# A change to a kernel

A Trainium2 kernel in raw Bass. Each change is traced through the code before it is run; then its result is given, and at the end why.

## The inputs

From the reference program:

~~~python
D_MODEL = 1024
BATCH = 1
SEQ = 256
DEPTH = 2
DEC_BATCH = 1
DEC_SEQ = 32
PAST_LEN = 512
CHUNK = 64
HEAD_DIM = 64
A_HEADS = 4
IDX_HEADS = 8
IDX_DIM = 32
TOPK_MAX = 256
B_GROUPS = 4
B_CHUNK = 128
C_HEADS = 4
D_HEADS = 4
BRANCH_WIDTH = 4 * HEAD_DIM
N_BRANCH = 4
D_FF = 2816
CONV_W = 3
Q_BLOCK = 128
ROPE_THETA = 10000.0
EPS = 1e-6
F_BIAS_INIT = 2.0
IN_SIZES = (A_HEADS * HEAD_DIM, A_HEADS * HEAD_DIM, A_HEADS * HEAD_DIM,
            IDX_HEADS * IDX_DIM, IDX_DIM, IDX_HEADS,
            B_GROUPS * HEAD_DIM, B_GROUPS * HEAD_DIM,
            C_HEADS * HEAD_DIM, C_HEADS * HEAD_DIM, C_HEADS * HEAD_DIM, C_HEADS,
            D_HEADS * HEAD_DIM, D_HEADS * HEAD_DIM, D_HEADS * HEAD_DIM)
IN_COLS = sum(IN_SIZES)
kernel_name = 'hybrid_streaming_encoder_step'
~~~

The reference program's inputs, by name, type and shape:

~~~text
x_prompt: float32 [1, 256, 1024]
x_sample: float32 [1, 32, 1024]
cache_a_k: float32 [2, 1, 512, 4, 64]
cache_a_v: float32 [2, 1, 512, 4, 64]
cache_a_kidx: float32 [2, 1, 512, 32]
cache_c_k: float32 [2, 1, 512, 4, 64]
cache_c_v: float32 [2, 1, 512, 4, 64]
cache_c_logf: float32 [2, 1, 512, 4]
cache_d_k: float32 [2, 1, 512, 4, 64]
cache_d_v: float32 [2, 1, 512, 4, 64]
state_ffn_conv: float32 [2, 1, 2, 5632]
c_prompt: float32 [1, 1024]
c_sample: float32 [1, 1024]
norm1_g: float32 [2, 1024]
norm2_g: float32 [2, 1024]
w_mod: float32 [2, 1024, 6144]
b_mod: float32 [2, 6144]
w_in: float32 [2, 1024, 3116]
f_bias: float32 [2, 4]
lnv_g: float32 [2, 256]
lnv_b: float32 [2, 256]
w_spatial: float32 [2, 4, 128, 128]
b_spatial: float32 [2, 4, 128]
w_branch: float32 [2, 4, 256, 1024]
w_gate: float32 [2, 1024, 4096]
b_gate: float32 [2, 4096]
w_out: float32 [2, 1024, 1024]
w_up: float32 [2, 1024, 5632]
w_conv: float32 [2, 3, 5632]
b_conv: float32 [2, 5632]
w_down: float32 [2, 2816, 1024]
final_g: float32 [1024]
~~~

## The kernel

This version passes the check below. Parts that the changes do not touch are left out, as marked.

~~~python
from contextlib import ExitStack
import concourse.bass as bass
from concourse import mybir
F32 = mybir.dt.float32
F32R = mybir.dt.float32r
ALU = mybir.AluOpType
ACT = mybir.ActivationFunctionType
X = mybir.AxisListType.X
P = 128
DM = 1024
DEPTH = 2
TP, TS = 256, 32
T = TP + TS
PAST = 512
HD = 64
NH = 4
IH = 8
IDX = 32
FF = 2816
KT = DM // P
FT = FF // P
SEL_P = (TP // 4) // 8
SEL_S = ((PAST + TS) // 4) // 8
EPS = 1e-6
MASKED = -1e30
INADMISSIBLE = -1e38
# ... lines 27 to 36 stand in the diff
F_AT, W_AT = 64, 96
PIECE = 1024
NMOD = 48
MOD_A = 16
MOD_A_PAIRS, MOD_PAIRS = MOD_A // 2, NMOD // 2
MOD_B_PAIRS = MOD_PAIRS - MOD_A_PAIRS
MOD_BLOCKS = NMOD // 4
Q_IN, Q_GATE, Q_BRANCH, Q_OUT, Q_UP = 0, 26, 58, 66, 74
Q_DOWN = Q_UP + 2 * FT
S_OUT, S_UP, S_DOWN = Q_OUT - 1, Q_UP - 1, Q_DOWN - 1
DOWN_SPLIT = (8, 7, 7)
BR_BANKS = (2, 3, 4, 6, 7)
IN_CHUNKS = ((0, 1), (1, 3), (3, 5), (5, 7), (7, 8), (8, 8))
UP_CHUNKS = ((0, 2), (2, 5), (5, 8))
BRANCHES = (1, 3, 2, 0)
NB = len(BRANCHES)
LATE = KT * (NB - 2) + 5
TILES = [("in", t) for t in range(NIN) if t != AKI]
for _b in range(NB):
    for _m in range(KT):
        TILES.append(("gate", _b, _m))
        if _b == NB - 1 and _m >= 4:
            TILES += [("branch", _g // KT, _g % KT) for _g in range(LATE - 1 + 3 * (_m - 4), LATE - 1 + 3 * (_m - 3))]
        elif _b:
            TILES.append(("branch", _b - 1, _m))
def late(tile):
    return KT * tile[1] + tile[2] - LATE if tile[0] == "branch" else -1
CHUNK0, TURN0 = [0], [0]
for _t in TILES:
    CHUNK0.append(CHUNK0[-1] + (2 if _t[0] == "branch" else KT))
# ... lines 67 to 82 left out
def parts_of(q):
    if q >= S_OUT:
        return [(("piece", NMOD + q + 1), 0, KT, 0)]
    if TILES[q] == ("in", MISC):
        return [(("half", AKI), 0, 0, 0), (("half", MISC), 0, 0, 1)]
# ... lines 88 to 111 left out
EARLY_CONST = C_QS + 32
C_PA, C_PI, C_ADM, C_CAUSAL, C_STRICT, C_STRICT1, C_SPAT, C_NTRI, C_NONE, C_REP = (EARLY_CONST + P * i for i in range(10))
C_COSA = C_REP + P
C_SINA, C_COSI, C_SINI = C_COSA + T, C_COSA + 2 * T, C_COSA + 3 * T
C_NEW = C_COSA + 4 * T
# ... lines 117 to 119 left out
NCONST = C_HALF + 2
# ... lines 121 to 133 left out
def encoder(nc, x_fm, mod_first, mod_vecs, c_fm, stream, vecs, consts, final_g, keys_t, vals, kidx_t, logf_past, w_sp_t,
            y_fm, o_proj, o_ki, o_vb, o_logf, o_conv):
    with ExitStack() as ctx:
# ... lines 137 to 152 left out
        cst, _, _ = place("cst", [P, NCONST], F32)
# ... lines 154 to 160 left out
        proj, proj_at, proj_n = place("proj", [P, NIN, T], F32)
# ... lines 162 to 185 left out
        scr = scratch("scr", [P, 2, T])
# ... lines 187 to 216 left out
        ps = ctx.enter_context(nc.psum_tensor("ps", [P, 8, 512], F32))
# ... lines 218 to 251 left out
        x_scaled = signal("x_scaled", 2 * KT)
        h_scaled = signal("h_scaled", 2 * KT)
# ... lines 254 to 260 left out
        swapped = signal("swapped", 7)
        roped = signal("roped", 7)
        w_turned = signal("w_turned", 1)
        ki_turned = signal("ki_turned", 1)
        ki_spread = signal("ki_spread", 1)
# ... lines 266 to 333 left out
        start_at.update(mod_read=MOD_A_PAIRS, rows_taken=1, rows_turned=1, mod_ready=1)
        settled = sem("settled")
        def upto(l, signal, k=None):
            n = per_layer[signal.name]
            return l * n + ((n if k is None else k) + start_at.get(signal.name, 0))
# ... lines 339 to 365 left out
        def _(sp):
# ... lines 367 to 373 left out
            sp.dma_start(cst[:, 0:EARLY_CONST], consts[:, 0:EARLY_CONST]).then_inc(start_loaded, 16)
            sp.dma_start(mvec[:], mod_vecs[:, 0:DEPTH * NMV]).then_inc(start_loaded, 16)
            load_first(8, MOD_A)
            for l in range(DEPTH):
                def load_piece(q):
# ... lines 379 to 381 left out
                    for tile, a, e, c in parts_of(q):
# ... lines 383 to 387 left out
                        elif tile[0] == "branch":
# ... lines 389 to 397 left out
                if l == 0:
                    sp.dma_start(cst[:, EARLY_CONST:], consts[:, EARLY_CONST:]).then_inc(consts_loaded, 16)
# ... lines 400 to 417 left out
                stores = dict(enumerate((AK, AV, CK, CV, DK, DV)))
                first_store = piece_at(33) + 6
                for q in range(RING, S_OUT):
# ... lines 421 to 439 left out
                    if q == first_store:
                        sp.wait_ge(roped, upto(l, roped))
                        sp.wait_ge(ki_spread, upto(l, ki_spread))
# ... lines 443 to 445 left out
                        sp.dma_start(o_ki[l], proj[0:IDX, AKI, :]).then_inc(proj_stored, 16)
                        sp.dma_start(o_vb[l, 0], proj[:, BV, TP:T]).then_inc(proj_stored, 16)
                        sp.dma_start(o_vb[l, 1], proj[:, BV + 1, TP:T]).then_inc(proj_stored, 16)
                        sp.dma_start(o_logf[l], lf[0:NH, :]).then_inc(proj_stored, 16)
                    if 0 <= q - first_store < 6:
                        t = stores[q - first_store]
                        sp.dma_start(o_proj[l, q - first_store], proj[:, t:t + 2, :]).then_inc(proj_stored, 16)
# ... lines 453 to 500 left out
        def _(pe):
            mm = nc.tensor.matmul
            ident = cst[:, C_ID:C_ID + P]
# ... lines 504 to 519 left out
            def sum_squares(l, n):
                pe.wait_ge(squares_added, upto(l, squares_added, (n - 1) * KT))
                mm(ps[:, 7, 0:T], cst[:, C_ONE:C_ONE + P], work[:, 0, :], start=True, stop=True).then_inc(sums_ready, 1)
# ... lines 523 to 530 left out
            for l in range(DEPTH):
# ... lines 532 to 544 left out
                        mm(out, whi[:, slot, a:b], high, start=(i == 0 and wcols[2]), stop=False)
                        mm(out, whi[:, slot, a:b], low, start=False, stop=False)
                        last = mm(out, wlo[:, slot, a:b], high, start=False, stop=(i == n - 1 and wcols[3]))
                    return last
                h_terms = [(k, hh[:, k, 0:T], hl[:, k, 0:T]) for k in range(KT)]
                up_terms = [(k, oh[:, k, :], ol[:, k, :]) for k in range(KT)]
                merged_terms = [(k, oh[:, c, 0:T], ol[:, c, 0:T]) for k, c in enumerate(MERGED_AT)]
                u_terms = {1: [(k, oh[:, k, :], ol[:, k, :]) for k in range(KT)],
                           2: [(k, hh[:, k, :], hl[:, k, :]) for k in range(KT)]}
                def first_tile(out, slot, n):
                    product(out, slot, (1, 0, True, False), u_terms[n][0:4], ul_ready, (n - 2) * KT)
                    sum_squares(l, n)
                    return product(out, slot, (1, 0, False, True), u_terms[n][4:KT], ul_ready, (n - 2) * KT + 4)
                def mixer_tile(n, out, terms, ready=None):
                    for i, (high, low) in enumerate(terms):
                        q, c = divmod(CHUNK0[n] + i, KT)
                        if i == 0 or c == 0:
                            pe.wait_ge(lo_ready, upto(l, lo_ready, q + 1))
                        if ready is not None:
                            pe.wait_ge(ready, upto(l, ready, i + 1))
                        slot, w = slot_for(l, q), slice(c * P, (c + 1) * P)
                        mm(out, whi[:, slot, w], high, start=(i == 0), stop=False)
                        mm(out, whi[:, slot, w], low, start=False, stop=False)
                        last = mm(out, wlo[:, slot, w], high, start=False, stop=(i == len(terms) - 1))
                    last.then_inc(piece_done, 1)
                pe.wait_ge(mod_ready, upto(l, mod_ready, 0))
                pe.sem_inc(settled, 1)
                def swap(n):
                    t = ROPED[n]
                    if l + n == 0:
# ... lines 575 to 583 stand in the diff
                    perm = C_PI if n < ROPED_EARLY else C_PA
                    if t == AKI:
                        mm(ps[0:IDX, SWAP_BANK[n], 0:T], cst[0:IDX, perm:perm + IDX], proj[0:IDX, MISC, :], start=True,
                           stop=True).then_inc(swapped, 1)
                        return
                    mm(ps[:, SWAP_BANK[n], 0:T], cst[:, perm:perm + P], proj[:, t, :], start=True, stop=True).then_inc(swapped, 1)
                def index_dots(n):
                    c, h = n // IH, n % IH
# ... lines 592 to 597 stand in the diff
                       proj[r:r + 32, AKI, 0:(c + 1) * P], start=True, stop=True).then_inc(dots, 1)
                def sample_dots(j):
                    if j == 0:
                        pe.wait_ge(scored, upto(l, scored, 2 * IH))
                        pe.wait_ge(kix_loaded, upto(l, kix_loaded))
                    else:
                        pe.wait_ge(relued, upto(l, relued, 2 * IH + 1))
                    for r in range(0, P, TS):
                        mm(ps[r:r + TS, 2, :], proj[r:r + TS, AQI + j, TP:T], kix[r:r + TS, :], start=True, stop=True,
                           skip_group_check=True)
                    for r in range(0, P, TS):
                        i = mm(ps[r:r + TS, 3, 0:TS], proj[r:r + TS, AQI + j, TP:T], proj[r:r + TS, AKI, TP:T], start=True,
                               stop=True, skip_group_check=True)
                    i.then_inc(dots, 1)
                def sum_sample_dots():
                    pe.wait_ge(w_stacked, upto(l, w_stacked))
                    pe.wait_ge(relued, upto(l, relued))
                    for j in range(2):
                        mm(ps[0:TS, 2, :], w_rows[:, j, :], positive[:, j, 0:PAST], start=(j == 0), stop=(j == 1))
                        i = mm(ps[0:TS, 3, 0:TS], w_rows[:, j, :], positive[:, j, PAST:], start=(j == 0), stop=(j == 1))
                    i.then_inc(dots_summed, 1)
                def turn_rows(t, sample_bank, turned_to):
                    for c, (a, n) in enumerate(((0, P), (P, P), (TP, TS))):
                        for j in range(2):
                            o = ps[:, 4, c * 256 + j * P:c * 256 + (j + 1) * P] if c < 2 else ps[0:n, sample_bank, j * P:(j + 1) * P]
                            i = turn(o, proj[:, t + j, a:a + n])
                    i.then_inc(turned_to, 1)
                def b_mean():
                    pe.wait_ge(w_stacked, upto(l, w_stacked))
                    pe.wait_ge(gelued, upto(l, gelued))
                    for j in range(2):
                        i = mm(ps[:, 7, 0:T], cst[:, C_ONE:C_ONE + P], proj[:, BV + j, :], start=(j == 0), stop=(j == 1))
                    i.then_inc(mean_ready, 1)
                def b_var():
                    pe.wait_ge(centred_squared, upto(l, centred_squared))
                    for j in range(2):
                        i = mm(ps[:, 7, 0:T], cst[:, C_ONE:C_ONE + P], scr[:, j, :], start=(j == 0), stop=(j == 1))
# ... lines 635 to 644 left out
                def d_scores(j):
                    if j:
                        pe.wait_ge(wt_ready, upto(l, wt_ready, 2))
                    k, q = proj[:, DK + j, :], proj[:, DQ + j, :]
                    pair = ((2, slice(0, 64)), (3, slice(64, P)))
# ... lines 650 to 660 left out
                def d_log_weights(h):
                    z, b = 2 + h % 2, h % 2
                    pe.wait_ge(keep_ready, upto(l, keep_ready, h + 1))
                    ntri, nones = cst[:, C_NTRI:C_NTRI + P], cst[:, C_NONE:C_NONE + P]
# ... lines 665 to 672 left out
                def d_values(j):
                    pe.wait_ge(wt_ready, upto(l, wt_ready, 2 * j + 2))
                    pair = [(64 * b, b, slice((2 * j + b) * 64, (2 * j + b + 1) * 64)) for b in range(2)]
# ... lines 676 to 688 left out
                def prompt_logits(n, c, q_t, k_t):
# ... lines 690 to 692 left out
                    for j in range(2):
                        for b in range(2):
                            r = 64 * b
                            i = mm(ps[:, 2 + b, j * nk:(j + 1) * nk], proj[r:r + 64, q_t + j, c * P:(c + 1) * P],
                                   proj[r:r + 64, k_t + j, 0:nk], start=(j == 0), stop=(n == 1), skip_group_check=True)
# ... lines 698 to 703 left out
                def sample_logits(n, k_t):
# ... lines 705 to 709 left out
                    else:
# ... lines 711 to 713 left out
                        rep = cst[0:TS, C_REP:C_REP + P]
# ... lines 715 to 718 left out
                    for h in range(NH):
                        i = mm(ps[TS * h:TS * (h + 1), 3, 0:TS], queries[:, h, :], proj[:, k_t + h // 2, TP:T], start=(n == 0),
# ... lines 721 to 739 left out
                def values(n, u):
# ... lines 741 to 745 left out
                    for j in (u - 1,) if u in (1, 2) else range(2):
                        pair = []
                        for b in range(2):
                            r, h = 64 * b, 2 * j + b
                            pair.append((b, ps[r:r + 64, 6 + j, :], slice(h * 64, (h + 1) * 64), slice(h * TS, (h + 1) * TS)))
# ... lines 751 to 753 left out
                        elif u < 3:
# ... lines 755 to 765 left out
                def attend(n, k, q_t, k_t, v_t):
                    if k == 0:
                        pe.wait_ge(probs_tok, upto(l, probs_tok, 4 * n))
                        pe.wait_ge(roped, upto(l, roped))
# ... lines 770 to 792 left out
                def branch_tile(q):
# ... lines 794 to 799 left out
                    elif j == 0:
                        pe.wait_ge(ol_ready, upto(l, ol_ready))
                    elif j - len(BR_BANKS) >= 3:
                        pe.wait_ge(merged_l, upto(l, merged_l, j - len(BR_BANKS) - 2))
                    elif j >= len(BR_BANKS):
# ... lines 805 to 807 left out
                for q, tile in enumerate(TILES):
# ... lines 809 to 811 left out
                        continue
                    t = slot_of(tile)
                    if l == 0 and t == 1:
                        continue
                    if l == 0 and t == 0:
                        pe.wait_ge(lo_ready, upto(l, lo_ready, 2))
                        for b in range(2):
                            pe.wait_ge(bank_free[b], taken(l, 0))
                        for k, high, low in h_terms:
                            pe.wait_ge(hl_ready, upto(l, hl_ready, k + 1))
                            for b in range(2):
                                i = product(ps[:, b, 0:T], b, (1, 0, k == 0, k == KT - 1), [(k, high, low)])
                                if k == KT - 1:
                                    i.then_inc(piece_done, 1)
                        continue
                    if l and q < NI:
                        pe.wait_ge(lo_ready, upto(l, lo_ready, q + 1))
                        pe.wait_ge(bank_free[q % 2], taken(l, q // 2))
                        o = ps[:, q % 2, 0:CC]
                        if t == 0:
                            i = first_tile(o, slot_for(l, q), 1)
                        else:
                            i = product(o, slot_for(l, q), (1, 0, True, True), u_terms[1])
                        i.then_inc(piece_done, 1)
                    else:
                        pe.wait_ge(bank_free[TURN0[q] % 2], taken(l, TURN0[q] // 2))
                        mixer_tile(q, ps[:, TURN0[q] % 2, 0:T], [(hh[:, k, 0:T], hl[:, k, 0:T]) for k in range(KT)],
                                   hl_ready if l and q == NI else None)
                    if TILES[q + 1:q + 2] and TILES[q + 1][0] == "branch" and late(TILES[q + 1]) < 0:
                        branch_tile(q + 1)
# ... lines 842 to 855 stand in the diff
                    if t == 8:
                        pe.wait_ge(w_read, upto(l, w_read))
                        mm(ps[:, 7, 32:32 + IH], cst[0:TS, C_REP:C_REP + P], small[0:TS, 32:40], start=True, stop=True).then_inc(w_spread, 1)
                    if t in (12, 14):
                        sample_dots((t - 12) // 2)
                    if t == 16:
                        sum_sample_dots()
                    if t == 10:
                        b_mean()
                    if t == 12:
                        b_var()
                    if t == 16:
                        pe.wait_ge(vb_ready, upto(l, vb_ready))
                        pe.wait_ge(scored, upto(l, scored, 2 * IH))
                        turn_rows(BV, 7, vb_turned)
                    if t == 18:
                        b_spatial()
                    if t == 19:
                        pe.wait_ge(scored, upto(l, scored))
                        pe.wait_ge(bank_free[0], taken(l, NIN // 2 - 5))
                        pe.wait_ge(bank_free[1], taken(l, NIN // 2 - 5))
                        pe.sem_inc(settled, 1)
                        turn_rows(DV, 3, v_turned)
                    if t == 20:
                        pe.wait_ge(kv_d_loaded, upto(l, kv_d_loaded))
                        pe.wait_ge(v_tok, upto(l, v_tok, 1))
                        d_scores(0)
                    if t == 21:
                        pe.wait_ge(ol_ready, upto(l, ol_ready, 2))
                        pe.wait_ge(v_tok, upto(l, v_tok, 1))
                        for h in range(NH):
                            j, r = h // 2, 64 * (h % 2)
                            i = mm(ps[0:TS, 6 + h % 2, j * TS:(j + 1) * TS], proj[r:r + 64, DK + j, TP:T],
                                   proj[r:r + 64, DQ + j, TP:T], start=(j == 0), stop=True, skip_group_check=True)
                        i.then_inc(znew_ready, 1)
                    if t == 23:
                        pe.wait_ge(znew_keep, upto(l, znew_keep))
                        for b in range(2):
                            i = mm(ps[0:TS, 6 + b, 0:2 * TS], cst[0:TS, C_NTRI:C_NTRI + TS], d_new[:, 0, b * 64:(b + 1) * 64],
# ... lines 895 to 910 left out
                    if 42 <= t < 52:
                        attend(1, t - 42, AQ, AK, AV)
# ... lines 913 to 974 left out
            mm(ps[:, 7, 0:T], cst[:, C_ONE:C_ONE + P], work[:, 0, :], start=True, stop=False)
            pe.wait_ge(squared, upto(DEPTH, squared, 0))
            mm(ps[:, 7, 0:T], cst[:, C_ONE:C_ONE + P], work[:, KT - 1, :], start=False, stop=True).then_inc(sums_ready, 1)
        @block.scalar
        def _(act):
            A = nc.scalar.activation
            eps = cst[:, C_EPS:C_EPS + 1]
# ... lines 982 to 991 left out
            for l in range(DEPTH):
                def in_order(ins, at=0):
                    count[0] += 1
                    ins.then_inc(act_own, 1)
                    act.wait_ge(act_own, count[0] + at)
# ... lines 997 to 1024 left out
                def root(n):
                    act.wait_ge(sums_ready, upto(l, sums_ready, n))
                    in_order(A(rstd[:], ps[:, 7, 0:T], ACT.Ln, scale=1.0 / DM, bias=eps))
# ... lines 1028 to 1033 left out
                def take_scaled(q):
                    t = TILES[q][1]
                    act.wait_ge(in_scaled, upto(l - 1, in_scaled, q + 1))
                    for g, (a, b, c) in enumerate(((0, TP, 0), (TP, T, TP + 2))):
                        i = A(proj[:, t, a:b], ps[:, q % 2, c:c + b - a], ACT.Identity, scale=cst[:, C_QS + t:C_QS + t + 1],
# ... lines 1039 to 1054 left out
                def take_proj(q, t, bank):
                    act.wait_ge(piece_done, upto(l, piece_done, q + 1))
                    A(proj[:, t, :], ps[:, bank, 0:T], ACT.Copy, scale=cst[:, C_QS + t:C_QS + t + 1]).then_inc(bank_free[bank], 1)
                def take_gate(q, b, m):
# ... lines 1059 to 1062 left out
                    elif g >= GB:
# ... lines 1064 to 1079 left out
                def soft_log(out, in_, logged):
                    in_order(A(out, in_, ACT.Abs))
                    in_order(A(out, out, ACT.Exp, scale=-1.0))
# ... lines 1083 to 1121 left out
                def attend(n, k, q_t):
                    if k == 1:
# ... lines 1124 to 1129 left out
                        if n:
                            act.wait_ge(roped, upto(l, roped))
                        for b in range(2):
                            i = A(queries[:, b:NH:2, :], proj[:, q_t:q_t + 2, TP:T], ACT.Copy, scale=cst[:, C_HALF + b:C_HALF + b + 1])
# ... lines 1134 to 1153 left out
                for q, tile in enumerate(TILES):
# ... lines 1155 to 1169 left out
                    if t == 8:
                        for i in range(2):
                            act.wait_ge(bank_free[i], taken(l, (in_no(BV + 2) + 1 - i) // 2))
                        A(proj[:, BU:BU + 4, :], proj[:, BU:BU + 4, :], ACT.Gelu_apprx_tanh).then_inc(gelued, 1)
                        exp_and_log()
                    if t == 12:
                        act.wait_ge(centred, upto(l, centred))
                        A(scr[:], proj[:, BV:BV + 2, :], ACT.Square).then_inc(centred_squared, 1)
                    if t == 13:
                        act.wait_ge(var_ready, upto(l, var_ready))
                        in_order(A(rstd[:], ps[:, 7, 0:T], ACT.Ln, scale=1.0 / 256, bias=eps))
                        A(rstd[:], rstd[:], ACT.Exp, scale=-0.5).then_inc(b_guess, 1)
                    if t == 14:
# ... lines 1183 to 1185 left out
                        in_order(A(fx, fl8[0:8, 1, :], ACT.Abs, bias=vec[0:8, V_FB:V_FB + 1]))
                        in_order(A(fx, fx, ACT.Exp, scale=-1.0))
# ... lines 1188 to 1223 left out
                    if 42 < t <= 52:
                        attend(1, t - 42, AQ)
# ... lines 1226 to 1256 left out
                def up_tile(p, odd, g, r):
                    u = 2 * odd + g
                    at = (lambda base: bass.ds(p + base, 1)) if not isinstance(p, int) else \
                        (lambda base: slice(p + base, p + base + 1))
# ... lines 1261 to 1306 left out
                def square_down(m):
# ... lines 1308 to 1310 left out
                    else:
                        in_order(A(x[:, m, :], x[:, m, :], ACT.Copy, scale=fg[:, m:m + 1]))
# ... lines 1313 to 1323 left out
        def _(dve):
# ... lines 1325 to 1328 left out
            V.tensor_scalar(cs, cs, 1.0, None, ALU.add).then_inc(c_ready, 1)
# ... lines 1330 to 1333 left out
            def newton(link, n):
                y, v = rstd[:], ps[:, 7, 0:T]
                link(V.scalar_tensor_tensor(v, v, n * EPS, y, ALU.add, ALU.mult))
                link(V.scalar_tensor_tensor(v, v, -0.5 / n, y, ALU.mult, ALU.mult))
                link(V.scalar_tensor_tensor(y, v, 1.5, y, ALU.add, ALU.mult))
            def add_square(l, n, k):
# ... lines 1340 to 1346 left out
                V.tensor_tensor(work[:, 0, :] if k == last else ps[:, 7, 0:T], ps[:, 7, 0:T], work[:, k, :],
                                ALU.add).then_inc(squares_added, 1)
# ... lines 1349 to 1351 left out
            def mod_add(bank, turned_rows, m0, blocks, at):
                dve.wait_ge(rows_turned, turned_rows)
                for m in range(4):
                    tiles = slice(m0 + m, m0 + 4 * blocks, 4)
                    i = V.tensor_tensor(mod[:, tiles, :],
                                        ps[:, bank, m * 32:m * 32 + 2 * blocks].rearrange("p (j g) -> p j g", g=2),
                                        mvec[:, at + m:at + 4 * blocks:4].unsqueeze(2).broadcast_to([P, blocks, 2]), ALU.add)
                i.then_inc(mod_ready, 1)
            def norm_scale(link, n, scale_at, g_at):
                link(V.tensor_scalar(norm_a[:, n], mod[:, scale_at:scale_at + KT, :], 1.0, None, ALU.add))
                link(V.tensor_tensor(norm_a[:, n], norm_a[:, n], mvec[:, g_at].unsqueeze(2).broadcast_to([P, KT, 2]), ALU.mult))
            dve.wait_ge(start_loaded, 16 * 2)
            quarter = lambda g: cst[:, C_ID + 32 * g:C_ID + 32 * g + 32]
            V.tensor_tensor(sel[:], quarter(0), quarter(1), ALU.add).then_inc(c_ready, 1)
            for g in (2, 3):
                dve.wait_ge(c_ready, g + 2)
                V.tensor_tensor(sel[:], sel[:], quarter(g), ALU.add).then_inc(c_ready, 1)
            V.tensor_reduce(quarters[:], cst[:, C_ID:C_ID + P].rearrange("p (g n) -> p g n", g=4), X, ALU.add).then_inc(c_ready, 1)
# ... lines 1370 to 1387 left out
            norm_scale(first_link, 0, KT, slice(M_G1, M_G1 + KT))
            count = [0]
            for l in range(DEPTH):
                def in_order(ins, at=0):
                    count[0] += 1
                    ins.then_inc(dve_own, 1)
                    dve.wait_ge(dve_own, count[0] + at)
                def affine(n, k, scaled):
                    for g, (a, b) in enumerate(((0, TP), (TP, T))):
                        o = work[:, k, a:b] if n == 1 else hup[:, k, a + 2 * g:b + 2 * g]
                        i = V.tensor_scalar(o, scaled[:, a:b], norm_a[:, n - 1, k, g:g + 1],
                                            mod[:, 24 * (n - 1) + k, g:g + 1], ALU.mult, ALU.add)
# ... lines 1400 to 1411 left out
                def scale_tile(t, bank, at, scale):
# ... lines 1413 to 1415 left out
                    if scale is None:
                        in_order(V.tensor_copy(shifts[:, j, :], gap))
                        st = V_ST + 2 * (j % 2) * FT + j // 2 * 2
                        V.tensor_copy(gap, vec[:, st:st + 2]).then_inc(state_in, 1)
                    else:
                        V.tensor_scalar(shifts[:, j, :], gap, scale, None, ALU.mult)
                    for a, b, c in ((0, TP, at), (TP, T, at + TP + 2)):
                        o = ps[:, bank, c:c + b - a]
                        i = V.tensor_tensor(o, o, rstd[:, a:b], ALU.mult)
                    i.then_inc(in_scaled if t < S_OUT else up_scaled, 1)
                def add_back(m, tile, gate_at, cols):
                    for g, ((a, b), c) in enumerate(zip(((0, TP), (TP, T)), cols)):
                        i = V.scalar_tensor_tensor(x[:, m, a:b], ps[:, tile % 2, c:c + b - a], mod[:, gate_at + m, g:g + 1],
                                                   x[:, m, a:b], ALU.mult, ALU.add)
                    i.then_inc(bank_free[tile % 2], 1)
                def u_low(n, m, tile):
                    dve.wait_ge(bank_free[tile % 2], taken(l, tile // 2 + 1))
                    if m:
                        dve.wait_ge(ul_ready, upto(l, ul_ready, (2 - n) * KT + m))
                    in_order(V.tensor_copy(ps[:, 6, 0:T], x[:, m, :]))
                    if n == 2:
                        add_square(l, 2, m)
                    else:
                        add_square(l + 1, 1, m)
                    dve.wait_ge(uh_ready, upto(l, uh_ready, (2 - n) * KT + m + 1))
                    uh, ul = (oh, ol) if n == 1 else (hh, hl)
                    if m == 0:
                        V.tensor_tensor(ul[:, :, TP:TP + 2], mod[:, 24 * (n - 1):24 * (n - 1) + KT, :],
                                        uh[:, :, TP:TP + 2].bitcast(F32), ALU.subtract)
                    for g, (a, b, o) in enumerate(((0, TP, 0), (TP, T, TP + 2))):
                        i = V.scalar_tensor_tensor(ul[:, m, o:o + b - a], ps[:, 6, a:b], norm_a[:, n - 1, m, g:g + 1],
                                                   uh[:, m, o:o + b - a].bitcast(F32), ALU.mult, ALU.subtract)
                    i.then_inc(ul_ready, 1)
# ... lines 1449 to 1454 stand in the diff
                        affine(1, k, work[:, k, :])
                        if k:
                            first_low(k - 1)
                    first_low(KT - 1)
                    dve.wait_ge(consts_loaded, 16 * 2)
                else:
                    dve.wait_ge(rstd_guess, upto(l, rstd_guess, 1))
                    newton(in_order, DM)
                    for t in range(NI):
                        scale_tile(t, t % 2, 0, cst[:, C_QS + TILES[t][1]:C_QS + TILES[t][1] + 1])
# ... lines 1465 to 1483 stand in the diff
                    a, nk, m = parts[c]
                    s = score[0:m, a:a + nk]
                    w = small[0:m, 16 + 8 * c + h:17 + 8 * c + h]
                    d = ps[:, DOT_BANKS[n % 4], 0:nk]
                    dve.wait_ge(relued, upto(l, relued, n + 1))
                    if h == 0:
                        V.tensor_scalar(s, d, w, None, ALU.mult).then_inc(scored, 1)
                    else:
                        dve.wait_ge(scored, upto(l, scored, n))
                        V.scalar_tensor_tensor(s, d, w, s, ALU.mult, ALU.add).then_inc(scored, 1)
                def choose(c, rounds, last=False):
                    a, nk, m = parts[c]
                    s = score[0:m, a:a + nk]
                    best = small[0:m, 40:48]
                    for _ in range(rounds):
                        dve.sem_inc(settled, 1)
                        in_order(V.max(best, s))
                        dve.sem_inc(settled, 1)
                        in_order(V.match_replace(s, best, s, TAKEN))
                    if last:
                        V.tensor_scalar(s, s, 0.5 * (TAKEN + INADMISSIBLE), MASKED, ALU.is_gt, ALU.mult).then_inc(chosen, 1)
                def take_low(j, t, k):
                    dve.wait_ge(oh_ready, upto(l, oh_ready, k + 1))
                    V.tensor_tensor(ol[:, t, 0:T], ps[:, 6 + j, 0:T], oh[:, t, 0:T].bitcast(F32), ALU.subtract).then_inc(ol_ready, 1)
                strict = cst[:, C_STRICT:C_STRICT + P]
                keep_new = d_new[:, 0, :].rearrange("p (b n) -> p b n", b=2)
                def mask_z(h):
                    z = ps[:, 2 + h % 2, :].rearrange("p (a n) -> p a n", n=P)[:, 0:3:2, :]
                    dve.wait_ge(z_ready, upto(l, z_ready, h + 1))
                    V.tensor_tensor(z, z, strict.unsqueeze(1).broadcast_to([P, 2, P]), ALU.add).then_inc(z_masked, 1)
                def keep(h):
                    b = h % 2
                    dve.wait_ge(z_log, upto(l, z_log, h + 1))
                    V.scalar_tensor_tensor(d_keep[:, b, :], ps[:, 2 + b, :], 0.0, d_keep[:, b, :], ALU.max, ALU.add).then_inc(keep_ready, 1)
# ... lines 1518 to 1522 left out
                def greatest(n, c):
# ... lines 1524 to 1527 left out
                    if c < 2:
                        nk, lg = (c + 1) * P, lg4(c)
                        if n == 0:
                            d = lg[:, :, :, c * P:(c + 1) * P]
                            m = cst[:, C_CAUSAL:C_CAUSAL + P].unsqueeze(1).unsqueeze(1).broadcast_to([P, 2, 2, P])
# ... lines 1533 to 1535 left out
                        in_order(V.tensor_tensor(d, d, m, ALU.add))
                        V.tensor_reduce(quad(small[:, 0:NH]), lg, X, ALU.max, negate=True).then_inc(max_ready, 1)
                    else:
                        lg = flat[:, 1024:1024 + PAST + TS]
                        if n == 0:
                            in_order(V.tensor_tensor(lg[:, PAST:], lg[:, PAST:], cst[:, C_NEW:C_NEW + TS], ALU.add))
                        V.tensor_reduce(small[:, 0:1], lg, X, ALU.max, negate=True).then_inc(max_ready, 1)
                def normalise(n, c):
# ... lines 1544 to 1547 left out
                    if c < 2:
                        nk = (c + 1) * P
                        in_order(V.reciprocal(small[:, 12:12 + NH], small[:, 8:8 + NH]))
                        i = V.tensor_tensor(probs[:, 0:NH * nk].rearrange("p (b j k) -> p b j k", b=2, j=2), lg4(c),
                                            quad(small[:, 12:12 + NH]).unsqueeze(3).broadcast_to([P, 2, 2, nk]), ALU.mult)
                    else:
                        nk = PAST + TS
                        in_order(V.reciprocal(small[:, 12:13], small[:, 8:9]))
# ... lines 1556 to 1590 left out
                def add_up(b, m):
# ... lines 1592 to 1596 left out
                    else:
                        dve.wait_ge(bank_free[TURN0[before] % 2], taken(l, TURN0[before] // 2 + 1))
                    if b == NB - 1:
                        V.tensor_tensor(y, y, sums_m[:, m, :], ALU.add).then_inc(merged, 1)
                    elif late(TILES[n]) >= 0:
                        V.tensor_tensor(sums_m[:, m, :], y, sums_m[:, m, :], ALU.add).then_inc(late_added, 1)
                    else:
                        V.tensor_tensor(sums_m[:, m, :], y, sums_m[:, m, :], ALU.add).then_inc(bank_free[TURN0[n] % 2], 1)
                def last_branch(a, e):
                    for m in range(a, e):
                        weigh(NB - 1, m)
                        if m > a:
                            add_up(NB - 1, m - 1)
                        if m > a + 1:
                            merged_low(m - 2)
                    add_up(NB - 1, e - 1)
                    for m in range(max(a, e - 2), e):
                        merged_low(m)
                last_rounds = {32: 1, 33: 2, 35: 2, 37: 2, 39: 1, 40: 2, 41: 2, 43: 2, 45: 2, 47: 1}
                assert sum(last_rounds.values()) == SEL_S
                for tile in TILES:
                    if tile[0] == "branch":
                        b, m = tile[1:]
                        if b < NB - 1:
                            weigh(b, m)
                            if b:
                                add_up(b, m)
                        elif m in LAST_GROUPS:
                            last_branch(m, LAST_GROUPS[m])
                        continue
# ... lines 1627 to 1634 stand in the diff
                        V.tensor_scalar(small[0:TS, 32:40], ps[0:TS, 7, 16:24], (IDX * IH) ** -0.5, None, ALU.mult).then_inc(w_read, 1)
# ... lines 1636 to 1643 stand in the diff
                            add_score(n)
                    if t == 11:
                        dve.wait_ge(mean_ready, upto(l, mean_ready))
                        for j in range(2):
                            i = V.scalar_tensor_tensor(proj[:, BV + j, :], ps[:, 7, 0:T], -1.0 / 256, proj[:, BV + j, :], ALU.mult, ALU.add)
                        i.then_inc(centred, 1)
                    if t == 9:
                        dve.wait_ge(w_spread, upto(l, w_spread))
                        w4 = small[:, 48:56].rearrange("p (j h) -> p j h", j=2)
                        in_order(V.tensor_tensor(w4, ps[:, 7, 32:32 + IH].rearrange("p (j h) -> p j h", j=2),
                                                 quarters[:].unsqueeze(1).broadcast_to([P, 2, 4]), ALU.mult))
                        in_order(V.tensor_reduce(small[:, 56:58], w4, X, ALU.add))
                        for j in range(2):
                            i = V.tensor_scalar(w_rows[:, j, :], sel[:], small[:, 56 + j:57 + j], None, ALU.mult)
                        i.then_inc(w_stacked, 1)
                    if t == 17:
                        dve.wait_ge(dots_summed, upto(l, dots_summed))
                        V.tensor_copy(score[0:TS, 3 * P:], flat[0:TS, 1024:1024 + PAST + TS]).then_inc(scored, 1)
                        dve.wait_ge(scored, upto(l, scored))
                    if t == 13:
                        dve.wait_ge(scored, upto(l, scored, 2 * IH))
                        for c in range(2):
                            d = score[:, parts[c][0] + c * P:parts[c][0] + (c + 1) * P]
                            in_order(V.tensor_tensor(d, d, cst[:, C_ADM:C_ADM + P], ALU.add))
                    if t == 14:
                        dve.wait_ge(b_guess, upto(l, b_guess))
                        newton(in_order, 256)
                        in_order(V.tensor_tensor(proj[:, BV:BV + 2, :], proj[:, BV:BV + 2, :],
                                                 rstd[:].unsqueeze(1).broadcast_to([P, 2, T]), ALU.mult))
                        for j in range(2):
                            i = V.tensor_scalar(proj[:, BV + j, :], proj[:, BV + j, :], vec[:, V_LG + j:V_LG + j + 1],
                                                vec[:, V_LB + j:V_LB + j + 1], ALU.mult, ALU.add)
                        i.then_inc(vb_ready, 1)
                    if t == 12:
                        V.tensor_copy(fl8[0:8, 1, :], proj[F_AT:F_AT + 8, MISC, :]).then_inc(f_moved, 1)
                    if t == 15:
                        dve.wait_ge(f_moved, upto(l, f_moved))
                        in_order(V.tensor_scalar(lf[:], fl8[0:8, 1, :], vec[0:8, V_FB:V_FB + 1], 0.0, ALU.add, ALU.min))
                        dve.wait_ge(f_log, upto(l, f_log))
                        ones8 = lambda n: cst[0:8, C_ONE:C_ONE + 1].broadcast_to([8, n])
                        in_order(V.tensor_tensor(lf[:], lf[:], fl8[0:8, 0, :], ALU.subtract))
                        in_order(V.tensor_tensor_scan(fcum[:, 0:TP], ones8(TP), lf[:, 0:TP], 0.0, ALU.mult, ALU.add))
                        in_order(V.tensor_tensor_scan(fcum[:, TP:TP + PAST], ones8(PAST), lfp[:], 0.0, ALU.mult, ALU.add))
                        in_order(V.tensor_tensor_scan(fcum[:, TP + PAST:], ones8(TS), lf[:, TP:T],
                                                      fcum[:, TP + PAST - 1:TP + PAST], ALU.mult, ALU.add))
                    if t == 16:
                        for b in range(2):
                            r = 64 * b
                            V.tensor_scalar(fr8[r:r + 8], fcum[:], cst[0:8, C_FR:C_FR + 1], cst[0:8, C_FR + 1:C_FR + 2], ALU.mult, ALU.add)
                            for j in range(2):
                                h = 2 * j + b
                                x0, x1 = (cst[0:8, C_FL + 2 * h + i:C_FL + 2 * h + i + 1] for i in range(2))
                                V.tensor_scalar(fl8[r:r + 8, j, 0:TP], fcum[:, 0:TP], x0, x1, ALU.mult, ALU.add)
                                i = V.tensor_scalar(fl8[r:r + 8, j, TP:T], fcum[:, TP + PAST:], x0, x1, ALU.mult, ALU.add)
# ... lines 1698 to 1700 left out
                    if t == 19:
                        dve.wait_ge(spatial_ready, upto(l, spatial_ready))
                        for j in range(2):
                            bs = vec[:, V_BS + j * P:V_BS + (j + 1) * P]
                            z = ps[:, 6 + j, 0:TP].rearrange("p (c n) -> p c n", c=2)
                            V.tensor_tensor(z, z, bs.unsqueeze(1).broadcast_to([P, 2, P]), ALU.add)
                            in_order(V.tensor_tensor(ps[:, 6 + j, TP:T], ps[:, 6 + j, TP:T], bs[:, 0:TS], ALU.add))
                            V.tensor_tensor(ps[:, 6 + j, 0:T], ps[:, 6 + j, 0:T], proj[:, BU + j, :], ALU.mult).then_inc(b_gated, 1)
# ... lines 1709 to 1714 left out
                    if t == 22:
                        dve.wait_ge(znew_ready, upto(l, znew_ready))
                        z4 = znew.rearrange("p b (j n) -> p b j n", j=2)
                        V.tensor_tensor(z4, z4, strict[0:TS, 0:TS].unsqueeze(1).unsqueeze(1).broadcast_to([TS, 2, 2, TS]), ALU.add).then_inc(znew_masked, 1)
                        mask_z(1)
                        keep(0)
                    if t == 23:
                        dve.wait_ge(znew_log, upto(l, znew_log))
                        V.scalar_tensor_tensor(keep_new, znew, 0.0, keep_new, ALU.max, ALU.add).then_inc(znew_keep, 1)
                        keep(1)
                        rotate(3)
                    if t == 24:
                        choose(1, 2)
                    if t == 25:
                        rotate(4)
                    if t == 27:
                        mask_z(2)
                        mask_z(3)
                        rotate(5)
# ... lines 1734 to 1738 left out
                    if t == 29:
                        rotate(6)
# ... lines 1741 to 1749 left out
                    if t == 54:
                        dve.wait_ge(mod_ready, upto(l, mod_ready, 1))
                        norm_scale(in_order, 1, 4 * KT, slice(l * NMV + M_G2, l * NMV + M_G2 + KT))
# ... lines 1753 to 1774 left out
                newton(in_order, DM)
                for j in range(3):
                    scale_tile(S_UP + j, up_bank(j), 2, None)
                    if j == 0:
                        in_order(V.tensor_copy(ps[:, 7, 0:T], rstd[:]))
                    normed(2, *UP_CHUNKS[j])
                def convolve(p, odd, g):
                    u = 2 * odd + g
                    at = (lambda base: bass.ds(p + base, 1)) if not isinstance(p, int) else \
                        (lambda base: slice(p + base, p + base + 1))
                    st = V_ST + 2 * g * FT
                    state = bass.ds(p * 2 + st, 2) if not isinstance(p, int) else slice(p * 2 + st, p * 2 + st + 2)
# ... lines 1787 to 1792 left out
                    conv_link(V.scalar_tensor_tensor(conv[:, u, :], up[:, 1:1 + CC], w[1], conv[:, u, :], ALU.mult, ALU.add))
                    V.scalar_tensor_tensor(conv[:, u, :], up[:, 0:CC], w[0], conv[:, u, :], ALU.mult, ALU.add).then_inc(convolved, 1)
# ... lines 1795 to 1798 left out
                def product_low(p, odd):
                    dve.wait_ge(fah_ready, upto(l, fah_ready, p + 1))
                    o = (bass.ds(p, 1) if not isinstance(p, int) else slice(p, p + 1))
                    V.tensor_tensor(fal[:, o, :], ps[:, PRODB + odd:PRODB + odd + 1, 0:CC], fah[:, o, :].bitcast(F32), ALU.subtract).then_inc(fal_ready, 1)
                def conv_link(ins):
                    in_order(ins, conv_at[0])
# ... lines 1805 to 1826 left out
                if l + 1 < DEPTH:
                    dve.wait_ge(mod_ready, upto(l, mod_ready, 2))
                    norm_scale(in_order, 0, KT, slice((l + 1) * NMV + M_G1, (l + 1) * NMV + M_G1 + KT))
                for m in range(KT):
# ... lines 1831 to 1834 left out
                    elif m < KT - 1:
# ... lines 1836 to 1847 left out
_OUTS = [("y_fm", (P, KT, T)), ("o_proj", (DEPTH, 6, P, 2, T)), ("o_ki", (DEPTH, IDX, T)), ("o_vb", (DEPTH, 2, P, TS)),
         ("o_logf", (DEPTH, NH, T)), ("o_conv", (DEPTH, P, 2 * FT, 4))]
def _constants(np):
# ... lines 1851 to 1853 left out
    for at, width in ((C_PA, HD), (C_PI, IDX)):
# ... lines 1855 to 1865 left out
    c[0:TS, C_REP:C_REP + P] = (np.arange(TS)[:, None] == j % TS)
    pos = np.concatenate([np.arange(TP), PAST + np.arange(TS)]).astype(np.float32)
    for width, cos_at, sin_at in ((HD, C_COSA, C_SINA), (IDX, C_COSI, C_SINI)):
# ... lines 1869 to 1871 left out
        c[:, cos_at:cos_at + T] = np.cos(ang)
        c[:, sin_at:sin_at + T] = np.sin(ang) * np.where(np.arange(P) % width < half, -1, 1)[:, None]
    c[:, C_NEW:C_NEW + TS] = np.where(np.arange(TS)[None, :] <= np.arange(P)[:, None] % TS, 0, MASKED)
    c[:, C_QS:C_QS + NIN] = 1
    for t in (AQ, CQ, DQ):
        c[:, C_QS + t:C_QS + t + 2] = HD ** -0.5
    c[WROW:WROW + IH, C_QS + MISC] = (IDX * IH) ** -0.5
# ... lines 1879 to 1967 left out
~~~

## The check

Each version is built for the chip and then run in the instruction-level simulator with its race detector on. The run must end, and the outputs must be finite and agree with the reference within bounds. A version can fail by a data race, a semaphore race, a deadlock, NaN or inf, wrong values, a read of memory that it has not written, or a refusal by the build. The simulator fills memory that was never written with NaN and refuses most reads of bytes that still belong to an earlier tile.

## Change 1, to the kernel above

~~~diff
--- before.py
+++ after.py
@@ -27,10 +27,10 @@
 TAKEN = -3e38
 AQI, AKI, MISC, BU, BV, DQ, DK, DV, AQ, AK, AV, CQ, CK, CV = 0, 2, 3, 4, 6, 8, 10, 12, 14, 16, 18, 20, 22, 24
 NIN = 26
-ROPED = (AQI, AQI + 1, AKI, AQ, AQ + 1, AK, AK + 1)
+ROPED = (AKI, AQI, AQI + 1, AQ, AQ + 1, AK, AK + 1)
 ROPED_EARLY = 3
-SWAP_AT = {4: (0, 1), 6: (2,), 22: (3,), 24: (4,), 26: (5,), 28: (6,)}
-SWAP_BANK = (4, 3, 4, 4, 4, 4, 4)
+SWAP_AT = {4: (0, 1, 2), 22: (3,), 24: (4,), 26: (5,), 28: (6,)}
+SWAP_BANK = (4, 3, 5, 4, 4, 4, 4)
 DOT_BANKS = (2, 3, 4, 6)
 MOD_BANK = 5
 FROW, WROW = 0, 32
@@ -575,9 +575,7 @@
                         pe.wait_ge(consts_loaded, 16 * 2)
                     i = in_no(MISC if t == AKI else t)
                     pe.wait_ge(bank_free[i % 2], taken(l, i // 2 + 1))
-                    if n == 2:
-                        pe.wait_ge(roped, upto(l, roped, 1))
-                    elif n == 3:
+                    if n == 3:
                         pe.wait_ge(v_tok, upto(l, v_tok, 1))
                     elif n > 3:
                         pe.wait_ge(roped, upto(l, roped, n))
@@ -592,6 +590,7 @@
                     j, r = h // 4, 32 * (h % 4)
                     if n == 0:
                         pe.wait_ge(ki_spread, upto(l, ki_spread))
+                        pe.wait_ge(roped, upto(l, roped, ROPED_EARLY))
                     elif n >= 4:
                         pe.wait_ge(scored, upto(l, scored, n - 3))
                     mm(ps[:, DOT_BANKS[n % 4], 0:(c + 1) * P], proj[r:r + 32, AQI + j, c * P:(c + 1) * P],
@@ -842,14 +841,13 @@
                     for n in SWAP_AT.get(t, ()):
                         swap(n)
                     if t == 6:
+                        pe.wait_ge(roped, upto(l, roped, 1))
+                        mm(ps[:, 4, 0:T], cst[0:IDX, C_REP:C_REP + P], proj[0:IDX, AKI, :], start=True, stop=True).then_inc(ki_turned, 1)
                         pe.wait_ge(bank_free[in_no(MISC) % 2], taken(l, in_no(MISC) // 2 + 1))
                         for b, (a, n) in enumerate(((0, P), (P, P), (TP, TS))):
                             i = mm(ps[0:n, 7, 8 * b:8 * b + IH], proj[W_AT:W_AT + IH, MISC, a:a + n],
                                    ident[W_AT:W_AT + IH, W_AT:W_AT + IH], start=True, stop=True)
                         i.then_inc(w_turned, 1)
-                    if t == 7:
-                        pe.wait_ge(roped, upto(l, roped, ROPED_EARLY))
-                        mm(ps[:, 3, 0:T], cst[0:IDX, C_REP:C_REP + P], proj[0:IDX, AKI, :], start=True, stop=True).then_inc(ki_turned, 1)
                     if 8 <= t < 12:
                         for n in range(4 * (t - 8), 4 * (t - 7)):
                             index_dots(n)
@@ -1449,6 +1447,22 @@
                 def first_low(k):
                     dve.wait_ge(hh_ready, upto(l, hh_ready, k + 1))
                     V.tensor_tensor(hl[:, k, 0:T], work[:, k, :], hh[:, k, 0:T].bitcast(F32), ALU.subtract).then_inc(hl_ready, 1)
+                def rotate(n):
+                    t, b = ROPED[n], SWAP_BANK[n]
+                    cos, sin = (C_COSI, C_SINI) if n < ROPED_EARLY else (C_COSA, C_SINA)
+                    dve.wait_ge(swapped, upto(l, swapped, n + 1))
+                    if t == AKI:
+                        k = slice(0, IDX)
+                        V.tensor_tensor(ps[k, b, 0:T], ps[k, b, 0:T], cst[k, sin:sin + T], ALU.mult)
+                        in_order(V.tensor_tensor(scr[k, n % 2, :], proj[k, MISC, :], cst[k, cos:cos + T], ALU.mult))
+                        V.tensor_tensor(proj[k, AKI, :], ps[k, b, 0:T], scr[k, n % 2, :], ALU.add).then_inc(roped, 1)
+                        return
+                    V.tensor_tensor(ps[:, b, 0:T], ps[:, b, 0:T], cst[:, sin:sin + T], ALU.mult)
+                    in_order(V.tensor_tensor(scr[:, n % 2, :], proj[:, t, :], cst[:, cos:cos + T], ALU.mult))
+                    V.tensor_tensor(proj[:, t, :], ps[:, b, 0:T], scr[:, n % 2, :], ALU.add).then_inc(roped, 1)
+                def spread_key():
+                    dve.wait_ge(ki_turned, upto(l, ki_turned))
+                    V.tensor_copy(proj[:, AKI, :], ps[:, 4, 0:T]).then_inc(ki_spread, 1)
                 if l == 0:
                     for k in range(KT):
                         dve.wait_ge(x_scaled, upto(l, x_scaled, k + 1))
@@ -1465,19 +1479,10 @@
                         if t == 0:
                             in_order(V.tensor_copy(ps[:, 7, 0:T], rstd[:]))
                         normed(1, *IN_CHUNKS[t])
-                def rotate(n):
-                    t, b = ROPED[n], SWAP_BANK[n]
-                    cos, sin = (C_COSI, C_SINI) if n < ROPED_EARLY else (C_COSA, C_SINA)
-                    dve.wait_ge(swapped, upto(l, swapped, n + 1))
-                    if t == AKI:
-                        k = slice(0, IDX)
-                        V.tensor_tensor(ps[k, b, 0:T], ps[k, b, 0:T], cst[k, sin:sin + T], ALU.mult)
-                        in_order(V.tensor_tensor(scr[k, n % 2, :], proj[k, MISC, :], cst[k, cos:cos + T], ALU.mult))
-                        V.tensor_tensor(proj[k, AKI, :], ps[k, b, 0:T], scr[k, n % 2, :], ALU.add).then_inc(roped, 1)
-                        return
-                    V.tensor_tensor(ps[:, b, 0:T], ps[:, b, 0:T], cst[:, sin:sin + T], ALU.mult)
-                    in_order(V.tensor_tensor(scr[:, n % 2, :], proj[:, t, :], cst[:, cos:cos + T], ALU.mult))
-                    V.tensor_tensor(proj[:, t, :], ps[:, b, 0:T], scr[:, n % 2, :], ALU.add).then_inc(roped, 1)
+                        if t == 3:
+                            rotate(0)
+                    rotate(1)
+                    spread_key()
                 parts = ((0, P, P), (P, 2 * P, P), (3 * P, PAST + TS, TS))
                 def add_score(n):
                     c, h = n // IH, n % IH
@@ -1627,8 +1632,9 @@
                     t = slot_of(tile)
                     if t == 5:
                         dve.wait_ge(vecs_loaded, upto(l, vecs_loaded))
-                        rotate(0)
-                        rotate(1)
+                        if l == 0:
+                            rotate(0)
+                            rotate(1)
                     if t == 7:
                         dve.wait_ge(w_turned, upto(l, w_turned))
                         V.tensor_scalar(small[:, 16:32], ps[:, 7, 0:16], (IDX * IH) ** -0.5, None, ALU.mult)
@@ -1636,8 +1642,8 @@
                         dve.wait_ge(w_read, upto(l, w_read))
                     if t == 7:
                         rotate(2)
-                        dve.wait_ge(ki_turned, upto(l, ki_turned))
-                        V.tensor_copy(proj[:, AKI, :], ps[:, 3, 0:T]).then_inc(ki_spread, 1)
+                        if l == 0:
+                            spread_key()
                         V.tensor_tensor(wsp[:], wsp[:], cst[:, C_SPAT:C_SPAT + P].unsqueeze(1).broadcast_to([P, 4, P]), ALU.mult).then_inc(spatial_masked, 1)
                     if 9 <= t < 13:
                         for n in range(4 * (t - 9), 4 * (t - 8)):
~~~

### Trace

1. The diff, in order.
   - Constants: `ROPED` becomes (AKI, AQI, AQI+1, AQ, ...). `SWAP_AT` puts swaps 0, 1, 2 at t=4. `SWAP_BANK` becomes (4, 3, 5, 4, 4, 4, 4).
   - PE `swap`: the n==2 wait on `roped` 1 goes.
   - PE `index_dots(0)`: gains a wait on `roped` 3.
   - PE at t==6: waits `roped` 1 and writes the spread key to bank 4. The t==7 block (bank 3, `roped` 3) goes.
   - DVE: `rotate` moves above the layer prologue, and `spread_key` is new and reads bank 4.
   - DVE prologue for l≥1: `rotate(0)` after chunk t==3, then `rotate(1)` and `spread_key()` after the loop.
   - DVE tile loop: the rotations at t==5 and the spread at t==7 run only for l==0. `rotate(2)` stays at t==7.

2. Tile numbering. `TILES` skips AKI=2, so q=0,1,2,3,4,5,6 are t=0,1,3,4,5,6,7. Thus in_no(AQI)=0, in_no(AQI+1)=1, in_no(MISC)=2, and t=4 is q=3. `IN_CHUNKS` has six entries. The definition of `NI` is left out; six entries fit NI=6, so q=0..5 are the rescaled tiles.

3. Swaps on PE. swap(0) has t=AKI, i=2, and waits bank_free[0] at taken(l,2). swap(1) has i=0 and waits bank_free[0] at taken(l,1). swap(2) has i=1 and waits bank_free[1] at taken(l,1). All three tiles precede q=3, so ACT can take them without anything later from PE. `n < ROPED_EARLY` still selects `C_PI` for all three, and `rotate` selects COSI/SINI for the same three. The `l + n == 0` wait on `consts_loaded` still comes before the first constant read. Mapping and values stay right.

4. Does DVE deadlock at l=1, t==3? It first runs scale_tile(3), which needs the q=3 product, then its chunk, then rotate(0) waiting `swapped` 1. PE, after the q=3 product, enters `for n in SWAP_AT.get(t, ())` and swap(0) needs only tile q=2 taken. `take_scaled(2)` on ACT waits in_scaled 3, which DVE raised at its t=2 trip. Nothing in that chain needs DVE past rotate(0), so it clears. Any ACT work tied to `normed` lies in omitted lines, and rotate(0) comes after that chunk's call.

5. The end of the prologue. At t=4 and 5 DVE scales q=4 and q=5. PE reaches q=5 after bank_free[1] at taken(l,2), that is q=3 taken, whose in_scaled 4 precedes rotate(0). After the loop rotate(1) waits `swapped` 2, raised at PE t=4. `spread_key` waits `ki_turned`, raised at PE t==6 after `roped` 1, which rotate(0) supplied. The PE matmul stands before the wait on bank_free for MISC, already met. The hl_ready values that PE wants at q==NI depend on `normed`, whose calls come before rotate(1). No cycle.

6. The same for l=0. DVE at t==5 does rotate(0), rotate(1), with swaps issued at PE t=4. PE t==6 gets `roped` 1, writes bank 4, then raises `w_turned`. DVE at t==7 waits `w_turned`, does rotate(2) with `swapped` 3 already raised, then spread_key. PE at t==8 waits `w_read`, raised before that. Clears.

7. Bank 4. swap(0) writes ps[0:32,4]; rotate(0) multiplies in place, reads it and increments `roped`. The new `mm(ps[:, 4, 0:T], ...)` waits `roped` 1, so it neither collides nor overwrites early. It reads proj[0:32, AKI], written by the instruction that makes that increment. `spread_key` reads bank 4 after `ki_turned` and only then overwrites AKI, so the PE read is also finished. index_dots(2) reuses bank 4 after index_dots(0)'s `ki_spread` wait.

8. Bank 3. swap(1) writes it, rotate(1) reads it, index_dots(1) rewrites it. At l=1 `ki_spread` follows rotate(1). At l=0 it follows too. The wait `roped` 3 also covers it.

9. Removed waits. The old t==7 `roped` 3 gave index_dots the finished AQI and AQI+1. At l=1 `ki_spread` now precedes rotate(2), so it alone no longer covers AQI+1. The added `pe.wait_ge(roped, upto(l, roped, ROPED_EARLY))` restores that. The old n==2 wait protected bank 4 from reuse; swap(2) now has bank 5.

10. Bank 5 is `MOD_BANK`. Can swap(2) hit unfinished modulation work? At the head of each layer PE has `pe.wait_ge(mod_ready, upto(l, mod_ready, 0))`, so the DVE adds out of earlier modulation are complete. The risk is this layer's modulation matmuls issued between t=4 and rotate(2) at DVE t=7, or an open accumulation whose bits swap(2)'s start would clear. Per the Trainium skill on PSUM, a first matmul clears the whole bank over its quadrants. The lines that issue those matmuls are left out; a printed consumer is at t==54. No printed line shows a conflict. Printed users of other phases take, among others, banks 2, 3, 4, 6, 7, and `BR_BANKS` avoids 5.

11. `scr`. rotate(0) writes scr[0:32,0], rotate(1) scr[:,1], rotate(2) scr[:,0]. The writes are on one engine and each product has `in_order` before its read; rotate(0)'s reader precedes rotate(2)'s write in DVE's strict FIFO, with `in_order` completions between. At l=1 rotate(0) now runs before PE finishes q=4 and q=5, which read oh and ol. `scratch("scr", ...)` may overlay another buffer, and its placement is left out. No printed line ties it to oh, ol or work.

12. Other moved reads. proj[0:32, MISC] is written by ACT's take_scaled(2), ordered by bank_free, PE and `swapped`. rotate uses only cst, so running before `vecs_loaded` is harmless. AKI overwritten at l=1 while layer 0's `o_ki` store reads it? The proj_stored wait is not printed; ACT rewrites MISC and its neighbours even earlier in the same layer, though that does not itself prove AKI's store done. This remains unseen.

13. Semaphores and legality. `roped` and `swapped` are each raised by one engine in the order 0..6; `ki_turned` and `ki_spread` once per layer. The wait at 1 on `roped` can be met only by rotate(0). The spread matmul has K=32, M=128, N=288 fp32 within one bank. Closure names exist before their first call, and `rotate` has its own t.

14. No fault follows from the printed lines. The riskiest new accesses are bank 5 for swap(2), closed against earlier modulation by the `mod_ready` wait, and the early scr write, whose placement is unseen. AQI+1 is closed by the added `roped` wait. The forecast is a pass, with a data race as the main alternative.

Verdict before the run: it passes the check (chance of passing: 80 in 100).

### Result

The version failed with a data race.

~~~text
PsumBankConflict: PSUM bank conflict (core 0): PE WRITE(ps) and the earlier DVE READ(ps) both use PSUM bank 7, partitions 0-31, and nothing orders them: the earlier instruction is DVE instruction #684 and engine PE is only synchronized with DVE instructions through #680.
Prior Instruction I-11112 : DVE TensorTensor wait:S[h_scaled]>=22 out=[dt.float32@ps_set+1026:[[4096, 128], [1, 288]]] in=[dt.float32@x_54_set+2016:[[2304, 128], [1, 288]], dt.float32@ps_set+3584:[[4096, 128], [1, 288]]] op=AluOpType.mult  update:S[x_scaled]++1
Current Instruction I-4586 :  PE Matmult wait:S[bank_free0]>=50 out=[dt.float32@ps_set+3584:[[4096, 128], [1, 8]]] in=[dt.float32@cst_52_set+266208:[[2772, 8], [1, 8]], dt.float32@proj_60_set+719712:[[7488, 8], [1, 128]]] start_tensor_calc=True stop_tensor_calc=True tile_size=(32, 128) tile_position=(96, 0) 
~~~

## Trying a fix

The message names PE's `w_turned` transpose, `proj[W_AT:W_AT + IH, MISC, a:a + n]` into bank 7, as the current instruction. The earlier one is DVE #684, which reads bank 7 and raises `x_scaled`. Its wait `h_scaled` 22 is 16 + 6 in layer 1, so it is likely the k=7 multiply inside `normed(1, *IN_CHUNKS[4])`, with `rstd` parked in bank 7. PE is synchronized only through #680. Before the change, PE's t==6 passed `swap(2)`'s wait on `roped` 1, and DVE raised that after the whole prologue. Now `rotate(0)` raises it after chunk 3, before k=7 is read; moving that rotation and dropping the wait in `swap` opened the gap. The repair here is to order the transposes after chunk 4. `rotate(1)` follows the loop, so `roped` 2 does this without delaying the spread matmul behind it.

~~~diff
--- before.py
+++ after.py
@@ -844,4 +844,5 @@
                         pe.wait_ge(roped, upto(l, roped, 1))
                         mm(ps[:, 4, 0:T], cst[0:IDX, C_REP:C_REP + P], proj[0:IDX, AKI, :], start=True, stop=True).then_inc(ki_turned, 1)
+                        pe.wait_ge(roped, upto(l, roped, 2))
                         pe.wait_ge(bank_free[in_no(MISC) % 2], taken(l, in_no(MISC) // 2 + 1))
                         for b, (a, n) in enumerate(((0, P), (P, P), (TP, TS))):
~~~

`rotate(1)` comes after every prologue read of bank 7, so `roped` 2 covers #684. It needs only swap 1, issued at t=4, and the product of q=5, issued before the new wait, so no cycle appears; in layer 0 it runs at DVE t==5, before the wait on `w_turned`. No count changes. The remaining risk is a hidden fault in the early `rotate(1)` and `spread_key()`, through the unseen placement of `scr` or the store of `AKI`. Chance of passing: 83 in 100.

The patched version passed the check.

The run confirms the order that `roped` 2 supplies, though not on a chip. It cures the fault, but holds PE behind `rotate(1)` too, which is more than the reported read needs. "dropping the wait in `swap`" opened nothing: t==6 still waits `upto(l, roped, 1)`. "It needs only swap 1" and q=5 is also too narrow: `rotate(1)` follows the k=7 multiply, which waits `h_scaled`. A wait after the bank_free wait for MISC would serve too.

## Why change 1 failed

The deciding rule is in the message and the Trainium skill on PSUM: two engines on one bank and quadrant must be ordered. Before the change, the position of `rotate(0)` in the tile loop gave that order. A chip would be exposed to a collision or an overwritten factor in columns 0 to 23, which the three matmuls of the loop write. That is not run.

The trace in hindsight. Step 9 is incomplete. It says, rightly, "The old n==2 wait protected bank 4 from reuse" and stops there. That wait stood in PE order before the bank 7 writes of the same t==6, and nothing in the trace asks what else it covered. Step 1 listed only the spread key for t==6, and steps 7, 8 and 10 check banks 4, 3 and 5; step 10 only names bank 7 among the banks of other phases, and no step checks it.

Steps 4 and 5 even place `rotate(0)` ahead of t=4 and 5, but use this for deadlock alone. With t=6 as q=5, the printed copy into `ps[:, 7, 0:T]` and the chunk (7, 8) after `rotate(0)` showed that `roped` 1 no longer meant the prologue was over. Step 6 checked `w_turned` for layer 0 only, where `rotate(0)` still follows the prologue. The body of `normed` is left out, but the copy and the calls after it called for that check. Step 14's "No fault follows" therefore did not hold, and its list of the riskiest accesses omits bank 7. The patched version keeps the early `rotate(0)` and takes its order from `rotate(1)`, which step 5 had already placed after the loop.

To carry over. When an increment moves earlier in its engine's program, list everything each wait on it used to order, including writes after the wait to other PSUM banks that the producer engine still reads.
